# A change to a kernel

A Trainium2 kernel in raw Bass. Each change is traced through the code before it is run; then its result is given, and at the end why.

## The inputs

From the reference program:

~~~python
D_MODEL = 1024
BATCH = 1
SEQ = 512
DEPTH = 1
DEC_BATCH = 8
DEC_SEQ = 8
PAST_LEN = 4096
PAGE_SIZE = 128
D_MIX = D_MODEL
DN_HEADS = 4
DN_DK = 128
DN_DV = 128
DN_QK = DN_HEADS * DN_DK
DN_V = DN_HEADS * DN_DV
DN_CONV = 4
DN_CHUNK = 64
QKV_DIM = 2 * DN_QK + DN_V
SG_GROUPS = 4
SG_CH = (D_MIX - DN_V) // SG_GROUPS
SG_WIDTH = SG_GROUPS * SG_CH
SG_CHUNK = 128
P_IN = QKV_DIM + DN_V + 2 * DN_HEADS + 2 * SG_WIDTH
MEM_LEN = 256
MEM_HEADS = 4
MEM_HD = D_MODEL // MEM_HEADS
PEER_HEADS = 8
PEER_NKEYS = 128
PEER_NEXP = PEER_NKEYS * PEER_NKEYS
PEER_DKEY = 128
PEER_TOPK = 16
PEER_BLOCK = 128
EPS = 1e-6
kernel_name = 'hymba_deltanet_sgu_peer_step'
F32 = jnp.float32
~~~

The reference program's inputs, by name, type and shape:

~~~text
x_prompt: float32 [1, 512, 1024]
x_sample: float32 [8, 8, 1024]
state_delta: float32 [1, 8, 4, 128, 128]
state_conv: float32 [1, 8, 3, 1536]
cache_mem_k: float32 [1, 8, 256, 4, 256]
cache_mem_v: float32 [1, 8, 256, 4, 256]
mem_prompt: float32 [1, 256, 1024]
w_in: float32 [1, 1024, 3080]
conv_w: float32 [1, 4, 1536]
a_log: float32 [1, 4]
dt_bias: float32 [1, 4]
o_norm_g: float32 [1, 128]
sg_ln_g: float32 [1, 4, 128]
sg_ln_b: float32 [1, 4, 128]
sg_w: float32 [1, 4, 128, 128]
sg_b: float32 [1, 4, 128]
w_out: float32 [1, 1024, 1024]
norm_mix_g: float32 [1, 1024]
norm_mem_g: float32 [1, 1024]
mem_norm_g: float32 [1, 1024]
w_mq: float32 [1, 1024, 1024]
w_mk: float32 [1, 1024, 1024]
w_mv: float32 [1, 1024, 1024]
w_mo: float32 [1, 1024, 1024]
norm_ffn_g: float32 [1, 1024]
peer_wq: float32 [1, 1024, 1024]
peer_keys: float32 [1, 8, 2, 128, 64]
peer_u: float32 [1, 16384, 1024]
peer_v: float32 [1, 16384, 1024]
final_norm_g: float32 [1024]
~~~

## The kernel

This version passes the check below. Parts that the changes do not touch are left out, as marked.

~~~python
from contextlib import ExitStack
import numpy as np
import concourse.bass as bass
from concourse import mybir
F32 = mybir.dt.float32
F32R = mybir.dt.float32r
BF16 = mybir.dt.bfloat16
U32 = mybir.dt.uint32
ALU = mybir.AluOpType
ACT = mybir.ActivationFunctionType
AX = mybir.AxisListType.X
P = 128
D = 1024
KT = D // P
SEQ = 512
NB = 8
DS = 8
NS = NB * DS
NT = SEQ + NS
# ... lines 20 to 26 left out
PH = 8
TOPK = 16
# ... lines 29 to 40 left out
G_MIX, G_MEM, G_MEMKV, G_FFN, G_FINAL, G_O, G_N = 0, 8, 16, 24, 32, 40, 41
R_ALOG, R_DT, R_LNG, R_LNB, R_SGB, R_N = 0, 4, 8, 520, 1032, 1544
# ... lines 43 to 70 left out
class Chain:
    def __init__(self, eng, sem):
        self.eng, self.sem, self.n = eng, sem, 0
    def after(self, ins):
        self.n += 1
        ins.then_inc(self.sem, 1)
        self.eng.wait_ge(self.sem, self.n)
# ... lines 78 to 80 left out
def norm_sums(pe, cst, sq, ps, n, squares, sums, bank=0):
# ... lines 82 to 87 left out
def norm_root(act, cst, ps, n, rstd, sums, roots, bank=0):
# ... lines 89 to 91 left out
def norm_scale(dve, chain, gains, g0, x, n, rstd, out, roots, normed, follow=None):
# ... lines 93 to 107 left out
WHOLE = [(0, 0, HALF), (1, HALF, HALF)]
class SplitTiles:
    def __init__(self, nc, ctx, sem, name, first=None):
        sb = lambda n, s, dt=F32: ctx.enter_context(nc.sbuf_tensor(name + n, s, dt))
        self.raw = sb("w_raw", [P, 3, KT, P])
        if first is None:
            hi, lo = sb("w_hi", [P, 2, KT, P], F32R), sb("w_lo", [P, 2, KT, P], F32R)
            self.hi, self.lo = [hi[:, 0], hi[:, 1]], [lo[:, 0], lo[:, 1]]
        else:
            self.hi, self.lo = ([nc.alloc_sbuf_tensor_at(name + n, [P, KT, P], F32R, offset=first + i * 4 * D)[:, :, :]]
                                for i, n in enumerate(("w_hi0", "w_lo0")))
        self.loaded = [sem(f"{name}w_loaded{i}") for i in range(3)]
        self.high, self.low, self.used = sem(name + "w_high"), sem(name + "w_low"), sem(name + "w_used")
# ... lines 121 to 138 left out
    def products(self, pe, m, ps, slot, xhi, xlo, chunks=WHOLE, parts=None):
        pe.wait_ge(self.low, m + 1)
        for k in range(KT):
            if parts is not None:
                pe.wait_ge(parts, k + 1)
            for n, (w, x) in enumerate(((self.hi, xhi), (self.hi, xlo), (self.lo, xhi))):
                for bank, c, size in chunks:
                    mm = pe.matmul(ps[:, 2 * slot + bank, 0:size], w[m % 2][:, k, :], x[:, k, c:c + size],
                                   start=(k == 0 and n == 0), stop=(k == KT - 1 and n == 2))
        mm.then_inc(self.used, 1)
# ... lines 149 to 156 left out
def mixer_inputs(nc, io, sem, hT, cst, gains, rows, ps, cT, zT, vv, gate):
    with ExitStack() as ctx:
        def sb(name, shape, dt=F32):
            return ctx.enter_context(nc.sbuf_tensor("in_" + name, shape, dt))
# ... lines 161 to 163 left out
        rstd = sb("rstd", [P, 2, NT])
# ... lines 165 to 176 left out
        made, taken = sem("in_made"), sem("in_taken")
# ... lines 178 to 186 left out
        ITEMS = [("tile", 0), ("ab", 0)] + [("tile", m) for m in range(1, 13)]
# ... lines 188 to 193 left out
        place = {item: i for i, item in enumerate(ITEMS)}
# ... lines 195 to 373 left out
def mixer_core(nc, io, sem, cst, gains, rows, ps, cT, zT, vv, gate, tiles, stored):
    NTILE = len(TILES)
    with ExitStack() as ctx:
        def sb(name, shape, dt=F32):
            return ctx.enter_context(nc.sbuf_tensor("dl_" + name, shape, dt))
# ... lines 379 to 402 left out
        rstd = sb("rstd", [P, 2, 512])
# ... lines 404 to 760 left out
        def _(dve):
# ... lines 762 to 782 left out
            def products(i):
                t0, n = TILES[i]
                dve.wait_ge(act_b, i + 1)
                dve.wait_ge(prep_mm, i + 1)
                dve.tensor_tensor(cT[:, 0:4, t0:t0 + n], cT[:, 0:4, t0:t0 + n], egr[i % 2][:, :, 0:n], ALU.mult
                                  ).then_inc(dve_e, 1)
                d = dec[i % 2][0:n, :, 0:n]
                m = cst[0:n, C_INCL:C_INCL + n] if n == P else cst[0:n, C_INCLS:C_INCLS + n]
                chain.after(dve.tensor_tensor(d, d, over(m, 1, H), ALU.mult))
                dve.tensor_tensor(QK[0:n, i, :, 0:n], hn(4, n, n), d, ALU.mult)
                chain.after(dve.tensor_tensor(MT[0:n, i, :, 0:n], hn(3, n, n), d, ALU.mult))
                dve.tensor_tensor(MT[0:n, i, :, 0:n], MT[0:n, i, :, 0:n], hn(1, n, n), ALU.mult)
                dve.tensor_tensor(kd[0:n, i], hn(6, P, n), last(ecols[0:n, i, 2, :].unsqueeze(2), P),
                                  ALU.mult).then_inc(prep_done, 1)
# ... lines 797 to 951 left out
def memory_attention(nc, io, sem, hT, cst, gains, ps):
# ... lines 953 to 958 left out
    with ExitStack() as ctx:
        def sb(name, shape, dt=F32):
            return ctx.enter_context(nc.sbuf_tensor("at_" + name, shape, dt))
# ... lines 962 to 967 left out
        qT = sb("qT", [P, KT, NT])
# ... lines 969 to 974 left out
        rstd, rstd_m = prob[:, 0].rearrange("p h m -> p (h m)"), prob[:, 1, 0]
# ... lines 976 to 978 left out
        tiles = SplitTiles(nc, ctx, sem, "at_")
# ... lines 980 to 985 left out
        taken, mv_turned, mv_taken = sem("at_taken"), sem("at_mv_turned"), sem("at_mv_taken")
        cache_loaded = [sem(f"at_cache_loaded{i}") for i in range(RING)]
        cache_used = sem("at_cache_used")
        scores, maxed, exped, scaled = sem("at_scores"), sem("at_maxed"), sem("at_exped"), sem("at_scaled")
        turned, turned_out, mixed = sem("at_turned"), sem("at_turned_out"), sem("at_mixed")
# ... lines 991 to 996 left out
        def _(sp):
# ... lines 998 to 1014 left out
            for m in range(QUERY + 3):
# ... lines 1016 to 1018 left out
                if m == KT + 4:
                    sp.wait_ge(taken, KT)
# ... lines 1021 to 1034 left out
        def _(pe):
            norm_sums(pe, cst, mvT, ps, MEM, squares_m, sums_m)
            for m in range(MEMORY):
                if m >= 4:
                    pe.wait_ge(taken, m - 3)
# ... lines 1040 to 1043 left out
            def turn_values(half, bank):
                pe.wait_ge(taken, KT + 4 * half + 4)
# ... lines 1046 to 1051 left out
            for m in range(MEMORY, QUERY):
                if m < MEMORY + 2:
                    pe.wait_ge(taken, 2 * (m - MEMORY) + MEMORY - 2)
                elif m == MEMORY + 2:
                    pe.wait_ge(mv_taken, 4)
                elif m >= MEMORY + 4:
                    pe.wait_ge(taken, m - 3)
# ... lines 1059 to 1061 left out
            pe.wait_ge(taken, QUERY)
            def score(i):
# ... lines 1064 to 1066 left out
                if i < LAST:
# ... lines 1068 to 1071 left out
                    mm.then_inc(scores, 1)
# ... lines 1073 to 1082 left out
            def turn(i):
                n = TILES[i][1]
                pe.wait_ge(scaled, i + 1)
                if i:
                    pe.wait_ge(turned_out, i)
# ... lines 1088 to 1091 left out
                mm.then_inc(turned, 1)
            def mix(i):
                pe.wait_ge(turned_out, i + 1)
# ... lines 1095 to 1134 left out
        def _(act):
# ... lines 1136 to 1142 left out
            for m in range(QUERY):
                tiles.split_high(act, m + 2)
                act.wait_ge(tiles.used, m + 1)
                if m < MEMORY:
                    dst = mkT if m < KT else mvT
                    act.copy(dst[:, m % KT], ps[:, m % 4, 0:MEM]).then_inc(taken, 1)
                else:
                    act.copy(in2(qT[:, m - MEMORY]), pair(ps, m, NT)).then_inc(taken, 1)
                if m < KT:
                    act.activation(qT[:, m, :], hT[:, m, :], ACT.Square).then_inc(squares, 1)
                elif m < MEMORY:
                    if m == KT:
                        norm_root(act, cst, ps, NT, rstd, sums, roots, 4)
                    elif KT + 2 <= m < KT + 6:
                        for k in range(2 * (m - KT - 2), 2 * (m - KT - 1)):
                            act.wait_ge(normed, k + 1)
                            act.copy(nhi[:, k, :], qT[:, k, :]).then_inc(high, 1)
            def turn_out(i):
                n = TILES[i][1]
                act.wait_ge(turned, i + 1)
                if i >= 2:
                    act.wait_ge(mixed, i - 1)
                act.copy(probT[:, i % 2, :, 0:n].rearrange("p (a j) n -> p a j n", a=2),
                         ps[:, 2:4, :].rearrange("p a (j n) -> p a j n", j=4)[:, :, :, 0:n]).then_inc(turned_out, 1)
            def mix_high(i):
                t0, n = TILES[i]
                bank = 4 if i < LAST else 6
                if i == LAST:
                    act.wait_ge(cache_used, 2 * NB)
                    act.copy(mixed_s.rearrange("p (a n) -> p a n", a=2), ps[0:NS, 4:6, :]).then_inc(sample_out, 1)
# ... lines 1173 to 1175 left out
            for i in range(len(TILES) + 2):
                if i < len(TILES):
                    n = TILES[i][1]
                    act.wait_ge(maxed, i + 1)
                    if i >= 2:
                        act.wait_ge(turned, i - 1)
# ... lines 1182 to 1193 left out
        def _(dve):
# ... lines 1195 to 1217 left out
            dve.wait_ge(taken, QUERY)
            for b in range(2):
                mask(b, qT[:, :, SEQ:NT])
            for i in range(len(TILES) + 2):
# ... lines 1222 to 1225 left out
                if i < len(TILES):
                    n = TILES[i][1]
                    s = small[0:n, i % 2]
                    if i < LAST:
                        dve.wait_ge(scores, i + 1)
# ... lines 1231 to 1241 left out
                if i == LAST + 2:
                    dve.wait_ge(turned_out, LAST + 1)
# ... lines 1244 to 1248 left out
            for m in range(KT):
                dve.wait_ge(tiles.used, QUERY + m + 1)
                dve.tensor_tensor(in2(hT[:, m]), in2(hT[:, m]), pair(ps, m, NT), ALU.add).then_inc(added, 1)
ND = 384
DT = ND // P
G0 = ND
NG = 2 * P
X0 = NT - NG
PICKS = PH * TOPK
SPICKS = PICKS // 2
NPICK = PICKS + SPICKS
LOWEST = -3.0e38
class Gather:
    FIXED = 5
    SLOTS = 7
    def __init__(self, nc, ctx, sem, hT):
        sb = lambda n, s, dt=F32: ctx.enter_context(nc.sbuf_tensor("ga_" + n, s, dt))
        self.ring = sb("ring", [P, self.FIXED, 2 * D])
        h_flat = hT[:, :, :].rearrange("p k n -> p (k n)")
        self.slots = [self.ring[:, i] for i in range(self.FIXED)] + \
                     [h_flat[:, i * 2 * D:(i + 1) * 2 * D] for i in range(self.SLOTS - self.FIXED)]
        self.flat = self.ring[:, :, :].rearrange("p a b -> p (a b)")
        self.x = sb("x", [P, 2, D])
        self.idx = sb("idx", [P, NPICK], U32)
        self.gate = sb("gate", [P, NPICK])
        self.dot = sb("dot", [P, NPICK])
        self.act = sb("act", [P, NPICK])
        self.weight = sb("weight", [P, NPICK])
        self.landed = [sem(f"ga_landed{i}") for i in range(self.SLOTS)]
        self.dots, self.gelus, self.weights, self.summed = (sem("ga_dots"), sem("ga_gelus"), sem("ga_weights"),
                                                            sem("ga_summed"))
# ... lines 1280 to 1293 left out
    def weigh(self, act, n):
# ... lines 1295 to 1297 left out
        act.activation(self.weight[:, n:n + 1], self.act[:, n:n + 1], ACT.Copy,
                       scale=self.gate[:, n:n + 1]).then_inc(self.weights, 1)
    def add(self, dve, n, acc):
# ... lines 1301 to 1303 left out
        if n == PICKS:
            ins = dve.tensor_scalar(acc, self.v(n), self.weight[:, n:n + 1], None, ALU.mult)
        else:
            ins = dve.scalar_tensor_tensor(out=acc, in0=self.v(n), scalar=self.weight[:, n:n + 1], in1=acc,
                                           op0=ALU.mult, op1=ALU.add)
# ... lines 1309 to 1316 stand in the diff
        nT, qT = (gather.flat[:, i * KT * NT:(i + 1) * KT * NT].rearrange("p (k n) -> p k n", k=KT) for i in range(2))
# ... lines 1318 to 1325 stand in the diff
        taken, low, g_high, g_low = sem("ps_taken"), sem("ps_low"), sem("ps_g_high"), sem("ps_g_low")
# ... lines 1327 to 1333 stand in the diff
        block = ctx.enter_context(nc.Block())
        @block.sync
        def _(sp):
            w = io["peer_wq"].rearrange("(k p) c -> p k c", p=P)
            for m in range(KT):
                tiles.load(sp, m, w[:, :, m * P:(m + 1) * P])
                if m == 3:
                    sp.wait_ge(keys_zero, 1)
                    sp.dma_start(kbd[0:64, :, 0:NKEY], io["keysT"][0:64]).then_inc(keys_loaded, 16)
                    sp.dma_start(kbd[64:P, :, NKEY:2 * NKEY], io["keysT"][64:P]).then_inc(keys_loaded, 16)
            sp.dma_start(io["saved"], hT[:, :, :]).then_inc(saved, 16)
            sp.wait_ge(saved, 16)
        @block.gpsimd
        def _(pool):
            pool.memset(kbd[:, :, :], 0.0).then_inc(keys_zero, 1)
            pool.memset(qS[:, :, :], 0.0).then_inc(q_zero, 1)
            for m in range(KT):
                tiles.split_low(pool, m)
# ... lines 1352 to 1388 stand in the diff
                    mm = pe.transpose(ps[:, 4 + 2 * i + k // 4, (k % 4) * P:(k % 4 + 1) * P],
                                      nS[:, k, :] if i else nT[:, k, G0:G0 + P], ident)
                mm.then_inc(turned, 1)
            pe.wait_ge(turned_out, 2)
            for k in range(KT):
                mm = pe.transpose(ps[:, 6 + k // 4, (k % 4) * P:(k % 4 + 1) * P], hT[:, k, G0:G0 + P], ident)
            mm.then_inc(acc_ready, 1)
        @block.scalar
        def _(act):
            norm_squares(act, hT, nT, squares)
            tiles.split_high(act, 0)
            norm_root(act, cst, ps, NT, rstd, sums, roots)
            tiles.split_high(act, 1)
            for k in range(KT):
# ... lines 1403 to 1418 stand in the diff
            def lows(k):
                dve.wait_ge(high, k + 1)
                dve.tensor_tensor(xlo[:, k, :], nT[:, k, 0:ND], xhi[:, k, :].bitcast(F32), ALU.subtract
                                  ).then_inc(low, 1)
                dve.wait_ge(g_high, k + 1)
                dve.tensor_tensor(glo[:, k, :], nT[:, k, X0:NT], ghi[:, k, :].bitcast(F32), ALU.subtract
                                  ).then_inc(g_low, 1)
            norm_scale(dve, chain, gains, G_FFN, hT, NT, rstd, nT, roots, normed, lows)
# ... lines 1427 to 1454 stand in the diff
        self.w = flat[:, 0:8 * ND].rearrange("p (s b t) -> p s b t", s=2, b=4)
        self.g = flat[:, 8 * ND:16 * ND].rearrange("p (s k b t) -> p s k b t", s=2, k=ND // 32, b=4)
        self.v = flat[:, 16 * ND:16 * ND + 2 * D].rearrange("p (e d) -> p e d", e=2)
        self.w_loaded = [sem(f"po_w_loaded{i}") for i in range(2)]
        self.g_loaded = [sem(f"po_g_loaded{i}") for i in range(2)]
        self.v_loaded = [sem(f"po_v_loaded{i}") for i in range(2)]
        self.h_stored = [sem(f"ex_h_stored{i}") for i in range(2)]
    def load_w(self, sp, io, q):
        for c in range(2):
            sp.wait_ge(self.h_stored[c], 16 * (q + 1))
        sp.dma_start(self.w[:, q % 2], io["acts"][q]).then_inc(self.w_loaded[q % 2], 16)
# ... lines 1466 to 1472 stand in the diff
            return ctx.enter_context(nc.sbuf_tensor("ex_" + name, shape, dt))
        u = sb("u", [P, 3, KT, P])
# ... lines 1475 to 1483 stand in the diff
        power = sb("power", [P, 2, PICKS], U32)
        wheref = ps[:, 3, 0:PH * 2 * TOPK].rearrange("p (h q a) -> p h q a", q=2, a=TOPK)
        digits = ps[:, 2, 0:TOPK + 1]
        picks = sb("picks", [P, DT, 3, PICKS])
        drops = sb("drops", [P, DT * PICKS])
        gpick = sb("gpick", [P, 2, PICKS])
        total = sb("total", [P, 2, DT * PH])
        pickT = sb("pickT", [P, 3, ND])
# ... lines 1492 to 1500 stand in the diff
        h_stored = output.h_stored
        seq, chosen, dropped, exps, gated = (sem("ex_seq"), sem("ex_chosen"), sem("ex_dropped"), sem("ex_exps"),
                                             sem("ex_gated"))
        turned, turned_out = sem("ex_turned"), sem("ex_turned_out")
# ... lines 1505 to 1510 left out
        def _(sp):
# ... lines 1512 to 1522 left out
            sp.dma_start(output.v[:, :, :], io["peer_v"].rearrange("(p e) d -> p e d", p=P)[:, 0:2, :]
                         ).then_inc(output.v_loaded[0], 16)
        @block.gpsimd
        def _(pool):
            def rest(j):
                pool.wait_ge(high, j + 1)
                if j >= 3:
                    pool.wait_ge(products, j - 2)
                pool.tensor_tensor(ulo[:, j % 3], u[:, j % 3], uhi[:, j % 3].bitcast(F32), ALU.subtract
                                   ).then_inc(low, 1)
# ... lines 1533 to 1539 stand in the diff
            for j in range(NKEY + 1):
                x = j - FIRST_SPREAD
                if 0 < x < QUADS // PER_STEP:
                    pool.wait_ge(hots, PER_STEP * (x + 1))
                if 0 < x <= QUADS // PER_STEP:
                    rest(j + 1)
                if j + 2 < NKEY and not 0 <= x < QUADS // PER_STEP:
# ... lines 1547 to 1554 left out
        def _(act):
            def first(j):
                act.wait_ge(u_loaded[j % 3], 16 * (j // 3 + 1))
                if j >= 3:
                    act.wait_ge(products, j - 2)
                act.copy(uhi[:, j % 3], u[:, j % 3]).then_inc(high, 1)
# ... lines 1561 to 1574 left out
            at = {}
# ... lines 1576 to 1579 left out
            for j in range(NKEY + 1):
                if j >= 1:
                    act.wait_ge(products, j)
# ... lines 1583 to 1587 left out
                if j + 2 < NKEY:
                    first(j + 2)
                if j % 2 == 0 and j:
# ... lines 1591 to 1597 stand in the diff
                    act.wait_ge(dropped, 2)
                    act.activation(drops[:, :], drops[:, :], ACT.Exp).then_inc(exps, 1)
                if j == FIRST_SPREAD:
                    scale(0)
                    scale(1)
                for x in range(PER_STEP):
                    q = PER_STEP * (j - FIRST_SPREAD) + x
# ... lines 1605 to 1615 left out
        def _(pe):
# ... lines 1617 to 1624 left out
            for j in range(NKEY):
                if j == FIRST_SPREAD:
                    pe.wait_ge(gated, 2)
                    for t in range(DT):
                        if t >= 2:
                            pe.wait_ge(turned_out, t - 1)
                        for q in range(3):
                            mm = pe.transpose(ps[:, 2 + t % 2, q * P:(q + 1) * P], picks[:, t, q, :], ident)
                        mm.then_inc(turned, 1)
                    pe.wait_ge(turned_out, DT)
# ... lines 1635 to 1637 left out
                for k in range(KT):
# ... lines 1639 to 1641 left out
                    if k == KT - 1:
                        mm.then_inc(products, 1)
# ... lines 1644 to 1647 left out
        def _(dve):
            done = 0
            dve.memset(idle[:, :], 0.0)
            dve.tensor_copy(digits, cst[:, C_IOTA:C_IOTA + TOPK + 1])
            def after(ins, search=False):
                nonlocal done
                done += 1
                ins.then_inc(seq, 1)
                dve.wait_ge(seq, done)
                if search:
                    dve.tensor_copy(idle[:, 0:1], idle[:, 1:2])
            iota = cst[:, C_IOTA:C_IOTA + P]
            x3 = bank_pair(ps, 4)
            acc = bank_pair(ps, 6)
            def pick(n):
                gather.product(dve, n, x3)
# ... lines 1664 to 1690 stand in the diff
                                            last(b4[:, :, 0, a0:a0 + na].unsqueeze(3), nb),
                                            over(b4[:, :, 1, 0:nb], 2, na), ALU.add)
                after(ins)
                between(3)
                for c in range(nh):
# ... lines 1696 to 1714 left out
                dve.tensor_scalar(c3[:, 0], flat, TOPK - 1, TOPK, ALU.bitwise_and, ALU.bitwise_or)
# ... lines 1716 to 1719 left out
                after(dve.tensor_tensor(c3[:, 2], c3[:, 0], p2[:, 0].bitcast(F32), ALU.mult))
                dve.tensor_scalar(c3[:, 0], c3[:, 2], 4, None, ALU.logical_shift_right)
# ... lines 1722 to 1728 stand in the diff
                    after(dve.tensor_tensor(eq, last(p2[:, q].bitcast(F32).unsqueeze(2), TOPK),
                                            over(digits[:, 1 - q:1 - q + TOPK], 1, nj), ALU.is_equal))
                    after(dve.tensor_tensor(e4, e4, over(wheref[:, 0:nh, q, :], 2, TOPK), ALU.mult))
                    after(dve.tensor_reduce(out[:, q, 0:nj], eq, AX, ALU.add))
                    between(6 + q)
            def nothing(i):
                return None
            heads = lambda ap: ap.rearrange("p (h a) -> p h a", a=TOPK)
# ... lines 1737 to 1746 stand in the diff
                dve.wait_ge(exps, k)
# ... lines 1748 to 1762 stand in the diff
            after(dve.tensor_reduce(total[:, 0, :], d3, AX, ALU.add))
            after(dve.reciprocal(total[:, 1, :], total[:, 0, :]))
            dve.tensor_tensor(picks[:, :, 2, :].rearrange("p i (h a) -> p i h a", a=TOPK),
                              d3.rearrange("p (i h) a -> p i h a", h=PH),
                              last(total[:, 1, :].rearrange("p (i h) -> p i h", h=PH).unsqueeze(3), TOPK),
                              ALU.mult).then_inc(gated, 1)
            for n in range(EARLY - 2, EARLY):
                pick(n)
            for t in range(DT):
                dve.wait_ge(turned, t + 1)
                dve.tensor_copy(pickT[:, :, t * P:(t + 1) * P],
                                ps[:, 2 + t % 2, 0:3 * P].rearrange("p (q t) -> p q t", q=3)).then_inc(turned_out, 1)
            dve.wait_ge(turned_out, DT)
            for q in range(QUADS):
# ... lines 1777 to 1782 left out
                if q % PER_STEP == PER_STEP - 1:
                    pick(EARLY + q // PER_STEP)
            for n in range(LOOP_PICKS - LATE, LOOP_PICKS):
# ... lines 1786 to 1792 stand in the diff
        def sb(name, shape, dt=F32):
            return ctx.enter_context(nc.sbuf_tensor("po_" + name, shape, dt))
        v_late = sb("v", [P, 2, D])
        v_pairs = [first.v, v_late]
        v = lambda e: v_pairs[e // 2 % 2][:, e % 2]
        vhi = sb("vhi", [P, 4, D], F32R)
        vlo = sb("vlo", [P, 4, D], F32R)
        w, g_sb = first.w, first.g
# ... lines 1801 to 1808 stand in the diff
        h_loaded, gain_loaded = sem("po_h_loaded"), sem("po_gain_loaded")
        v_high, v_low, weighted, w_high, w_low = (sem("po_v_high"), sem("po_v_low"), sem("po_weighted"),
                                                  sem("po_w_high"), sem("po_w_low"))
        products, whole = sem("po_products"), sem("po_whole")
# ... lines 1813 to 1828 left out
        def _(sp):
# ... lines 1830 to 1840 left out
            for e in range(NKEY):
                if e == 1:
                    for c in range(2):
                        sp.wait_ge(first.h_stored[c], 16 * (NKEY // 4))
                if e in (1, 3, 5, 7):
                    k = e - 1
                    sp.dma_start(hC[:, k:k + 2, 0:ND], io["saved"][:, k:k + 2, 0:ND]).then_inc(h_loaded, 16)
                    sp.dma_start(hC[:, k:k + 2, ND:HC], io["saved"][:, k:k + 2, SEQ:NT]).then_inc(h_loaded, 16)
                if e == 19:
                    sp.dma_start(gain[:, :], io["final_g"].partition_broadcast(P)).then_inc(gain_loaded, 16)
# ... lines 1851 to 1864 left out
        def root(act, i):
            n = size_of(i)
            if i == 0:
                act.wait_ge(gather.summed, PICKS)
# ... lines 1869 to 1873 left out
            act.activation(stat[0:n, 1, i:i + 1], stat[0:n, 0, i:i + 1], ACT.Sqrt, bias=cst[0:n, C_EPS:C_EPS + 1],
                           scale=1.0 / D).then_inc(roots, 1)
        @block.scalar
        def _(act):
            def high(e):
                act.wait_ge(v_loaded[e // 2 % 2], 16 * (e // 4 + 1))
                if e >= 4:
                    act.wait_ge(products, e - 3)
                act.copy(vhi[:, e % 4], v(e)).then_inc(v_high, 1)
            def first_w(q):
                act.wait_ge(weighted, q + 1)
                if q >= 2:
                    act.wait_ge(products, 4 * q - 4)
                act.copy(whi[:, q % 2], w[:, q % 2]).then_inc(w_high, 1)
# ... lines 1888 to 1903 left out
        def _(pe):
            for e in range(NKEY):
# ... lines 1906 to 1916 left out
                if e < NKEY - 1:
                    mm.then_inc(products, 1)
# ... lines 1919 to 1924 left out
            pe.wait_ge(gather.summed, NPICK)
# ... lines 1926 to 1934 left out
        def _(dve):
# ... lines 1936 to 1951 left out
            def scale(i):
# ... lines 1953 to 1956 left out
                dve.scalar_tensor_tensor(out=out_of(i)[0:n, :], in0=src_of(i)[0:n, :], scalar=stat[0:n, 2, i:i + 1],
                                         in1=gain[0:n, :], op0=ALU.mult, op1=ALU.mult).then_inc(normed, 1)
# ... lines 1959 to 1982 left out
def build(nc, io):
    with ExitStack() as ctx:
        def sb(name, shape, dt=F32):
            return ctx.enter_context(nc.sbuf_tensor(name, shape, dt))
        held = []
        def sem(name):
            held.append(nc.alloc_semaphore(name=name))
            return held[-1]
# ... lines 1991 to 1994 left out
        ps = ctx.enter_context(nc.psum_tensor("ps", [P, 8, 512], F32))
        hT = sb("hT", [P, KT, NT])
        cst = sb("cst", [P, C_N])
        gains = sb("gains", [P, G_N])
        with ExitStack() as mixer:
            rows = mixer.enter_context(nc.sbuf_tensor("rows", [P, R_N], F32))
# ... lines 2001 to 2004 left out
            gate = mixer.enter_context(nc.sbuf_tensor("gate", [P, 5, 8], F32))
            mixer_inputs(nc, io, sem, hT, cst, gains, rows, ps, cT, zT, vv, gate)
            tiles = SplitTiles(nc, mixer, sem, "ou_", v_place)
            stored = sem("dl_stored")
            mixer_core(nc, io, sem, cst, gains, rows, ps, cT, zT, vv, gate, tiles, stored)
            mixer_output(nc, io, sem, hT, ps, cT, tiles, stored)
        free_semaphores()
        memory_attention(nc, io, sem, hT, cst, gains, ps)
# ... lines 2013 to 2026 stand in the diff
def token_major(a):
    return np.ascontiguousarray(a.transpose(2, 1, 0).reshape(a.shape[2], -1))
def layouts(x):
    g = lambda a: np.asarray(a).reshape(-1, P).T
    return {
        "xT": feature_major(np.concatenate([np.asarray(x["x_prompt"]).reshape(SEQ, D),
                                            np.asarray(x["x_sample"]).reshape(NS, D)])),
# ... lines 2034 to 2062 left out
    io = {n: nc.dram_tensor("in_" + n, list(a.shape), F32, kind="ExternalInput").ap() for n, a in arrays.items()}
# ... lines 2064 to 2089 left out
~~~

## The check

Each version is built for the chip and then run in the instruction-level simulator with its race detector on. The run must end, and the outputs must be finite and agree with the reference within bounds. A version can fail by a data race, a semaphore race, a deadlock, NaN or inf, wrong values, a read of memory that it has not written, or a refusal by the build. The simulator fills memory that was never written with NaN and refuses most reads of bytes that still belong to an earlier tile.

## Change 1, to the kernel above

~~~diff
--- before.py
+++ after.py
@@ -1309,8 +1309,45 @@
         ins.then_inc(self.summed, 1)
 def bank_pair(ps, b):
     return ps[:, b:b + 2, :].rearrange("p a n -> p (a n)")
-def peer_scores(nc, io, sem, hT, cst, gains, ps, xhi, xlo, scores, gather):
-    CHUNKS = 2 * DT + 3
+FOUND_HEADS = 7
+class Found:
+    def __init__(self, nc, ctx, sem):
+        place = ctx.enter_context(nc.sbuf_tensor("found", [P, 2, 16 * DT + 24, TOPK], F32))
+        self.place = place[:, :, :, :].rearrange("p q r a -> p (q r a)")
+        self.best = place[:, 0]
+        self.where = place[:, 1].bitcast(U32)
+        self.idle = ctx.enter_context(nc.sbuf_tensor("found_idle", [P, 2], F32))
+        self.seq, self.done = sem("found_seq"), 0
+    def after(self, dve, ins):
+        self.done += 1
+        ins.then_inc(self.seq, 1)
+        dve.wait_ge(self.seq, self.done)
+        dve.tensor_copy(self.idle[:, 0:1], self.idle[:, 1:2])
+    def stage(self, dve, scores, pairs, between=None):
+        rows = [r + q for r in pairs for q in range(2)]
+        best, where = self.best, self.where
+        for r in rows:
+            ins = dve.max(best[:, r, 0:8], scores[:, r, :])
+        self.after(dve, ins)
+        if between:
+            between(0)
+        for r in rows:
+            ins = dve.max_index(where[:, r, 0:8], best[:, r, 0:8], scores[:, r, :])
+        self.after(dve, ins)
+        for r in rows:
+            ins = dve.match_replace(scores[:, r, :], best[:, r, 0:8], scores[:, r, :], LOWEST)
+        self.after(dve, ins)
+        if between:
+            between(1)
+        for r in rows:
+            ins = dve.max(best[:, r, 8:16], scores[:, r, :])
+        self.after(dve, ins)
+        if between:
+            between(2)
+        for r in rows:
+            ins = dve.max_index(where[:, r, 8:16], best[:, r, 8:16], scores[:, r, :])
+        self.after(dve, ins)
+def peer_scores(nc, io, sem, hT, cst, gains, ps, xhi, xlo, scores, gather, found):
     with ExitStack() as ctx:
         def sb(name, shape, dt=F32):
             return ctx.enter_context(nc.sbuf_tensor("ps_" + name, shape, dt))
@@ -1318,8 +1355,8 @@
         ghi = sb("ghi", [P, KT, NG], F32R)
         glo = sb("glo", [P, KT, NG], F32R)
         nS = sb("nS", [P, KT, P])
-        qS = sb("qS", [P, PH, P])
-        rstd = sb("rstd", [P, NT])
+        qS = gather.x[:, 1, :].rearrange("p (h t) -> p h t", h=PH)
+        rstd = gather.x[:, 0, 0:NT]
         tiles = SplitTiles(nc, ctx, sem, "ps_")
         kbd = sb("kbd", [P, PH, 2 * NKEY])
         squares, sums, roots, normed = sem("ps_squares"), sem("ps_sums"), sem("ps_roots"), sem("ps_normed")
@@ -1327,7 +1364,7 @@
         keys_zero, keys_loaded = sem("ps_keys_zero"), sem("ps_keys_loaded")
         score_mm, score_out, high, dve_seq = (sem("ps_score_mm"), sem("ps_score_out"), sem("ps_high"),
                                               sem("ps_dve_seq"))
-        doubled, q_zero, q_doubled = sem("ps_doubled"), sem("ps_q_zero"), sem("ps_q_doubled")
+        doubled, q_zero = sem("ps_doubled"), sem("ps_q_zero")
         turned, turned_out, acc_ready, saved = (sem("ps_turned"), sem("ps_turned_out"), sem("ps_acc_ready"),
                                                 sem("ps_saved"))
         ident = cst[:, C_ID:C_ID + P]
@@ -1352,37 +1389,39 @@
         @block.tensor
         def _(pe):
             norm_sums(pe, cst, nT, ps, NT, squares, sums)
-            for m in range(KT):
-                if m >= 4:
-                    pe.wait_ge(taken, m - 3)
+            def products(m):
+                if m >= 2:
+                    pe.wait_ge(taken, m - 1)
                 pe.wait_ge(tiles.low, m + 1)
                 for k in range(KT):
                     if m == 0:
                         pe.wait_ge(low, k + 1)
                         pe.wait_ge(g_low, k + 1)
                     for n, (w, x, g) in enumerate(((tiles.hi, xhi, ghi), (tiles.hi, xlo, glo), (tiles.lo, xhi, ghi))):
-                        pe.matmul(ps[:, 2 * (m % 4), 0:X0], w[m % 2][:, k, :], x[:, k, 0:X0],
+                        pe.matmul(ps[:, 2 * (m % 2), 0:X0], w[m % 2][:, k, :], x[:, k, 0:X0],
                                   start=(k == 0 and n == 0), stop=(k == KT - 1 and n == 2))
-                        mm = pe.matmul(ps[:, 2 * (m % 4) + 1, 0:NG], w[m % 2][:, k, :], g[:, k, :],
+                        mm = pe.matmul(ps[:, 2 * (m % 2) + 1, 0:NG], w[m % 2][:, k, :], g[:, k, :],
                                        start=(k == 0 and n == 0), stop=(k == KT - 1 and n == 2))
                 mm.then_inc(tiles.used, 1)
-            pe.wait_ge(taken, KT)
-            pe.wait_ge(keys_loaded, 32)
-            for c in range(CHUNKS):
-                if c >= 4:
-                    pe.wait_ge(score_out, c - 3)
-                for x in range(4):
-                    out = ps[:, 2 * (c % 4) + x // 2, (x % 2) * 256:(x % 2 + 1) * 256]
-                    if c < CHUNKS - 1:
-                        h = 4 * (c % 2) + x
-                        mm = pe.matmul(out, qT[:, h, (c // 2) * P:(c // 2 + 1) * P], kbd[:, h, :], start=True, stop=True)
-                    else:
-                        if x == 0:
-                            pe.wait_ge(q_doubled, 1)
-                        pe.matmul(out, qS[:, x, :], kbd[:, x, :], start=True, stop=False)
-                        mm = pe.matmul(out, qS[:, 4 + x, :], kbd[:, 4 + x, :], start=False, stop=True)
+            def head_scores(h):
+                pe.wait_ge(taken, h + 1)
+                if h == 0:
+                    pe.wait_ge(keys_loaded, 32)
+                else:
+                    pe.wait_ge(score_out, h)
+                for t in range(DT + 1):
+                    mm = pe.matmul(ps[:, 6 + t // 2, (t % 2) * 256:(t % 2 + 1) * 256], qT[:, h, t * P:(t + 1) * P],
+                                   kbd[:, h, :], start=True, stop=True)
+                if h >= 4:
+                    pe.matmul(ps[:, 5, 0:256], qS[:, h - 4, :], kbd[:, h - 4, :], start=True, stop=False)
+                    mm = pe.matmul(ps[:, 5, 0:256], qS[:, h, :], kbd[:, h, :], start=False, stop=True)
                 mm.then_inc(score_mm, 1)
-            pe.wait_ge(score_out, CHUNKS - 1)
+            products(0)
+            for m in range(1, KT):
+                products(m)
+                head_scores(m - 1)
+            head_scores(PH - 1)
+            pe.wait_ge(score_out, PH)
             pe.wait_ge(doubled, 1)
             for i in range(2):
                 for k in range(KT):
@@ -1403,16 +1442,29 @@
                 act.wait_ge(normed, k + 1)
                 act.copy(xhi[:, k, :], nT[:, k, 0:ND]).then_inc(high, 1)
                 act.copy(ghi[:, k, :], nT[:, k, X0:NT]).then_inc(g_high, 1)
+            def take_scores(h):
+                act.wait_ge(score_mm, h + 1)
+                ins = act.copy(scores[:, 0:16 * (DT + 1), :].rearrange("p (t r) k -> p t r k", r=16)[:, :, 2 * h:2 * h + 2, :],
+                               ps[:, 6:8, :].rearrange("p a (t r k) -> p (a t) r k", t=2, r=2))
+                if h >= 4:
+                    r = 16 * (DT + 1) + 2 * (h - 4)
+                    ins = act.copy(scores[:, r:r + 2, :].rearrange("p r k -> p (r k)"), ps[:, 5, 0:256])
+                ins.then_inc(score_out, 1)
+            act.wait_ge(q_zero, 1)
             for m in range(KT):
                 if m + 2 < KT:
                     tiles.split_high(act, m + 2)
                 act.wait_ge(tiles.used, m + 1)
-                act.copy(qT[:, m, 0:X0], ps[:, 2 * (m % 4), 0:X0])
-                act.copy(qT[:, m, X0:NT], ps[:, 2 * (m % 4) + 1, 0:NG]).then_inc(taken, 1)
-            for c in range(CHUNKS):
-                act.wait_ge(score_mm, c + 1)
-                act.copy(scores[:, 8 * c:8 * c + 8, :].rearrange("p (a x) k -> p a (x k)", a=2),
-                         ps[:, 2 * (c % 4):2 * (c % 4) + 2, :]).then_inc(score_out, 1)
+                act.copy(qT[:, m, 0:X0], ps[:, 2 * (m % 2), 0:X0])
+                s = NS * (m // 4)
+                act.copy(qS[:, m, s:s + NS], ps[:, 2 * (m % 2) + 1, NG - NS:NG])
+                act.copy(qT[:, m, X0:NT], ps[:, 2 * (m % 2) + 1, 0:NG]).then_inc(taken, 1)
+                if m:
+                    take_scores(m - 1)
+            take_scores(PH - 1)
+            for i in range(2):
+                act.wait_ge(turned, i + 1)
+                act.copy(gather.x[:, i, :], bank_pair(ps, 4 + 2 * i)).then_inc(turned_out, 1)
         @block.vector
         def _(dve):
             chain = Chain(dve, dve_seq)
@@ -1427,28 +1479,23 @@
             dve.wait_ge(normed, KT)
             dve.tensor_copy(nS[:, :, :].rearrange("p k (a n) -> p k a n", a=2), over(nT[:, :, SEQ:NT], 2, 2)
                             ).then_inc(doubled, 1)
-            dve.wait_ge(q_zero, 1)
-            dve.wait_ge(taken, KT)
-            dve.tensor_copy(qS[:, 0:4, 0:NS], qT[:, 0:4, SEQ:NT])
-            dve.tensor_copy(qS[:, 4:8, NS:P], qT[:, 4:8, SEQ:NT]).then_inc(q_doubled, 1)
-            for i in range(2):
-                dve.wait_ge(turned, i + 1)
-                dve.tensor_copy(gather.x[:, i, :], bank_pair(ps, 4 + 2 * i)).then_inc(turned_out, 1)
-FIRST_SPREAD = 85
+            for h in range(FOUND_HEADS):
+                dve.wait_ge(score_out, h + 1)
+                found.stage(dve, scores, [16 * t + 2 * h for t in (DT, 0, 1)] + ([16 * (DT + 1) + 2 * (h - 4)] if h >= 4 else []))
+FIRST_SPREAD = 58
 PER_STEP = 3
 QUADS = ND // 4
-EARLY = 48
-LATE = 20
+EARLY = 36
+LATE = 34
 LOOP_PICKS = EARLY + QUADS // PER_STEP + LATE
 SLOTS = 72
+FIRST_PICK = 13
 def pick_step(n):
-    if n < EARLY - 2:
-        return 20 + 4 * n // 3
     if n < EARLY:
-        return FIRST_SPREAD - 1
+        return min(FIRST_PICK + 11 * n // 9, FIRST_SPREAD - 1)
     if n < LOOP_PICKS - LATE:
         return FIRST_SPREAD + n - EARLY
-    return FIRST_SPREAD + QUADS // PER_STEP + (n - LOOP_PICKS + LATE) // 2
+    return FIRST_SPREAD + QUADS // PER_STEP + 9 * (n - LOOP_PICKS + LATE) // 8
 class Firsts:
     def __init__(self, sem, scores):
         flat = scores[:, :, :].rearrange("p c k -> p (c k)")
@@ -1466,7 +1513,7 @@
     def load_g(self, sp, io, q):
         sp.dma_start(self.g[:, q % 2], io["gates"].rearrange("k p e t -> p k e t")[:, :, 4 * q:4 * q + 4, :]
                      ).then_inc(self.g_loaded[q % 2], 16)
-def peer_experts(nc, io, sem, cst, ps, xhi, xlo, scores, gather, output):
+def peer_experts(nc, io, sem, cst, ps, xhi, xlo, scores, gather, found, output):
     NG_QUADS = 8
     with ExitStack() as ctx:
         def sb(name, shape, dt=F32):
@@ -1475,9 +1522,6 @@
         uhi = sb("uhi", [P, 3, KT, P], F32R)
         ulo = sb("ulo", [P, 3, KT, P], F32R)
         h = sb("h", [P, 2, 2, ND])
-        best = sb("best", [P, 16, TOPK])
-        where = sb("where", [P, 16, TOPK], U32)
-        lookup = sb("lookup", [P, TOPK, PICKS])
         top = sb("top", [P, PH, TOPK])
         topi = sb("topi", [P, PH, TOPK], U32)
         code = sb("code", [P, 3, PICKS], U32)
@@ -1492,9 +1536,9 @@
         idle = sb("idle", [P, 2])
         s_flat = scores[:, :, :].rearrange("p c k -> p (c k)")
         spread = [s_flat[:, i * 32 * P:(i + 1) * 32 * P].rearrange("p (e t) -> p e t", t=32) for i in range(2)]
-        l_flat = lookup[:, :, :].rearrange("p a j -> p (a j)")
+        l_flat = s_flat[:, 16 * DT * P:16 * (DT + 1) * P]
         cand = l_flat[:, 0:PH * SLOTS].rearrange("p (h c) -> p h c", h=PH)
-        quads = [l_flat[:, 0:1024], l_flat[:, 1024:2048], s_flat[:, 64 * P:72 * P]]
+        quads = [found.place[:, 0:1024], found.place[:, 1024:2048], s_flat[:, 64 * P:72 * P]]
         hot = [x.rearrange("p (i t k) -> p i t k", i=2, t=4) for x in quads]
         u_loaded = [sem(f"ex_u_loaded{i}") for i in range(3)]
         high, low, products, gelus = sem("ex_high"), sem("ex_low"), sem("ex_products"), sem("ex_gelus")
@@ -1533,7 +1577,7 @@
             at = {}
             for n in range(LOOP_PICKS + 4):
                 before = n - gather.SLOTS
-                step = 13 if before < 0 else pick_step(min(before + 2, LOOP_PICKS - 1)) + 1
+                step = 8 if before < 0 else pick_step(min(before + 2, LOOP_PICKS - 1)) + 1
                 at.setdefault(min(step, NKEY), []).append(n)
             rest(0)
             rest(1)
@@ -1591,7 +1635,7 @@
                     act.wait_ge(gelus, j)
                     c = (j // 2 - 1) % 2
                     act.dma_start(io["acts"][(j - 2) // 4, :, 2 * c:2 * c + 2, :], h[:, c]).then_inc(h_stored[c], 16)
-                if j == pick_step(0) - 1:
+                if j == FIRST_PICK - 2:
                     act.wait_ge(dropped, 1)
                     act.activation(gather.gate[:, :], gather.gate[:, :], ACT.Exp).then_inc(exps, 1)
                 if j == FIRST_SPREAD - 2:
@@ -1664,27 +1708,8 @@
                 if n >= 2:
                     gather.add(dve, n - 2, acc)
             def select(row, nh, drop, out, between):
-                s = scores[:, row:row + 2 * nh, :]
                 nj = nh * TOPK
-                for c in range(2 * nh):
-                    ins = dve.max(best[:, c, 0:8], s[:, c, :])
-                after(ins, True)
-                between(0)
-                for c in range(2 * nh):
-                    ins = dve.max_index(where[:, c, 0:8], best[:, c, 0:8], s[:, c, :])
-                after(ins, True)
-                for c in range(2 * nh):
-                    ins = dve.match_replace(s[:, c, :], best[:, c, 0:8], s[:, c, :], LOWEST)
-                after(ins, True)
-                between(1)
-                for c in range(2 * nh):
-                    ins = dve.max(best[:, c, 8:16], s[:, c, :])
-                after(ins, True)
-                between(2)
-                for c in range(2 * nh):
-                    ins = dve.max_index(where[:, c, 8:16], best[:, c, 8:16], s[:, c, :])
-                after(ins, True)
-                b4 = best[:, 0:2 * nh, :].rearrange("p (h q) a -> p h q a", q=2)
+                b4 = found.best[:, row:row + 2 * nh, :].rearrange("p (h q) a -> p h q a", q=2)
                 dve.memset(cand[:, 0:nh, 65:SLOTS], LOWEST)
                 for a0, na, nb, c0 in ((0, 1, 16, 0), (1, 2, 8, 16), (3, 4, 4, 32), (7, 8, 2, 48), (15, 1, 1, 64)):
                     ins = dve.tensor_tensor(cand[:, 0:nh, c0:c0 + na * nb].rearrange("p h (a b) -> p h a b", a=na),
@@ -1722,7 +1747,7 @@
                 after(dve.tensor_scalar(c3[:, 1], c3[:, 2], TOPK - 1, None, ALU.bitwise_and))
                 dve.tensor_copy(p2[:, 0].bitcast(F32), c3[:, 0])
                 after(dve.tensor_tensor(p2[:, 1].bitcast(F32), c3[:, 1], p2[:, 1].bitcast(F32), ALU.mult))
-                dve.tensor_copy(wheref[:, 0:nh], where[:, 0:2 * nh, :].rearrange("p (h q) a -> p h q a", q=2))
+                dve.tensor_copy(wheref[:, 0:nh], found.where[:, row:row + 2 * nh, :].rearrange("p (h q) a -> p h q a", q=2))
                 eq = l_flat[:, 0:nj * TOPK].rearrange("p (j a) -> p j a", a=TOPK)
                 e4 = eq.rearrange("p (h j) a -> p h j a", h=nh)
                 for q in range(2):
@@ -1737,10 +1762,13 @@
             def list_rows(c0, n):
                 dve.scalar_tensor_tensor(out=gather.idx[:, c0:c0 + n], in0=gpick[:, 0, 0:n], scalar=float(NKEY),
                                          in1=gpick[:, 1, 0:n], op0=ALU.mult, op1=ALU.add).then_inc(chosen, 1)
+            SAMPLE = 16 * (DT + 1)
+            found.stage(dve, scores, [16 * DT + 2 * h for h in range(FOUND_HEADS, PH)] +
+                        [SAMPLE + 2 * (h - 4) for h in range(FOUND_HEADS, PH)])
             select(16 * DT, PH, heads(gather.gate[:, 0:PICKS]), gpick, nothing)
             list_rows(0, PICKS)
             dve.wait_ge(chosen, 1)
-            select(16 * DT + 16, PH // 2, heads(gather.gate[:, PICKS:NPICK]), gpick, nothing)
+            select(SAMPLE, PH // 2, heads(gather.gate[:, PICKS:NPICK]), gpick, nothing)
             list_rows(PICKS, SPICKS)
             dve.tensor_copy(idle[:, 0:1], idle[:, 1:2]).then_inc(dropped, 1)
             def norm_gates(d, nh, out, k):
@@ -1748,15 +1776,21 @@
                 after(dve.tensor_reduce(total[:, 0, 0:nh], d, AX, ALU.add))
                 after(dve.reciprocal(total[:, 1, 0:nh], total[:, 0, 0:nh]))
                 dve.tensor_tensor(out, d, last(total[:, 1, 0:nh].unsqueeze(2), TOPK), ALU.mult).then_inc(gated, 1)
-            def between(t, i):
-                if t == 0 and i == 0:
-                    g = heads(gather.gate[:, :])
-                    norm_gates(g, NPICK // TOPK, g, 1)
-                if t < DT - 1 or i < 7:
-                    for x in range(2):
-                        pick(16 * t + 2 * i + x)
+            at = [0]
+            def two_picks(i):
+                for n in range(at[0], min(at[0] + 2, EARLY - 2)):
+                    pick(n)
+                at[0] = min(at[0] + 2, EARLY - 2)
+            found.stage(dve, scores, [16 * t + 2 * h for t in range(2) for h in range(FOUND_HEADS, PH)])
+            g = heads(gather.gate[:, :])
+            norm_gates(g, NPICK // TOPK, g, 1)
+            two_picks(0)
             for t in range(DT):
-                select(16 * t, PH, heads(drops[:, t * PICKS:(t + 1) * PICKS]), picks[:, t], lambda i: between(t, i))
+                if t == 2:
+                    found.stage(dve, scores, [16 * t + 2 * h for h in range(PH)], two_picks)
+                select(16 * t, PH, heads(drops[:, t * PICKS:(t + 1) * PICKS]), picks[:, t], two_picks)
+            for n in range(at[0], EARLY - 2):
+                pick(n)
             dve.tensor_copy(idle[:, 0:1], idle[:, 1:2]).then_inc(dropped, 1)
             dve.wait_ge(exps, 2)
             d3 = heads(drops[:, :])
@@ -1786,7 +1820,7 @@
                 pick(n)
             for n in range(LOOP_PICKS - 2, LOOP_PICKS):
                 gather.add(dve, n, acc)
-def peer_output(nc, io, sem, cst, ps, scores, gather, first):
+def peer_output(nc, io, sem, cst, ps, scores, gather, found, first):
     GROUPS = NKEY // 4
     HC = ND + NS
     with ExitStack() as ctx:
@@ -1801,8 +1835,7 @@
         whi = sb("whi", [P, 2, 4, ND], F32R)
         hC = sb("hC", [P, KT, HC])
         wlo = sb("wlo", [P, 2, 4, ND], F32R)
-        acc_s = sb("acc_s", [P, D])
-        gain = sb("gain", [P, D])
+        acc_s, gain = found.place[:, 0:D], found.place[:, D:2 * D]
         y3 = sb("y3", [P, D])
         stat = sb("stat", [P, 3, 5])
         v_loaded, hg_loaded, gg_loaded = first.v_loaded, first.w_loaded, first.g_loaded
@@ -2013,14 +2046,15 @@
         free_semaphores()
         with ExitStack() as peer:
             gather = Gather(nc, peer, sem, hT)
+            found = Found(nc, peer, sem)
             scores = peer.enter_context(nc.sbuf_tensor("scores", [P, 16 * DT + 24, NKEY], F32))
             with ExitStack() as dense:
                 xhi = dense.enter_context(nc.sbuf_tensor("xhi", [P, KT, ND], F32R))
                 xlo = dense.enter_context(nc.sbuf_tensor("xlo", [P, KT, ND], F32R))
                 first = Firsts(sem, scores)
-                peer_scores(nc, io, sem, hT, cst, gains, ps, xhi, xlo, scores, gather)
-                peer_experts(nc, io, sem, cst, ps, xhi, xlo, scores, gather, first)
-            peer_output(nc, io, sem, cst, ps, scores, gather, first)
+                peer_scores(nc, io, sem, hT, cst, gains, ps, xhi, xlo, scores, gather, found)
+                peer_experts(nc, io, sem, cst, ps, xhi, xlo, scores, gather, found, first)
+            peer_output(nc, io, sem, cst, ps, scores, gather, found, first)
 def feature_major(a):
     a = np.asarray(a)
     return np.ascontiguousarray(a.T.reshape(-1, P, a.shape[0]).transpose(1, 0, 2))
~~~

### Trace

1. The diff in order.
 - `Found`: new SBUF `found` [P,2,72,16] and `found_idle` [P,2], semaphore `found_seq`, a five-pass `stage`.
 - `peer_scores`: `qS` and `rstd` move into `gather.x`; `q_doubled` goes.
 - PE: products on banks 0-3, head scores on banks 5-7, interleaved.
 - ACT: `take_scores`, copies into `qS`, and the `gather.x` copies, formerly on DVE.
 - DVE: sample doubling removed; `found.stage` for heads 0-6.
 - Constants: FIRST_SPREAD 58, EARLY 36, LATE 34, FIRST_PICK 13, a new `pick_step`.
 - `peer_experts`: `best`, `where`, `lookup` removed; `l_flat` is scores rows 48-63; two of the three `quads` lie in `found.place`; `select` loses its top-k passes over `scores`; picks go through `two_picks`.
 - `peer_output`: `acc_s` and `gain` lie in `found.place`.

2. Product banks. `products(m)` writes banks 2*(m%2) and +1. For m=2 it waits `taken` >= 1, so ACT has emptied banks 0 and 1; for m=7 it waits `taken` >= 6, so tile 5 is out of banks 2 and 3. At m=0 the norm sums in banks 0 and 1 have been consumed, because `low` follows `normed`, which follows `roots`. This closes.

3. Score banks. `head_scores(h)` writes 6 + t//2 for t=0..3, and bank 5 when h >= 4. For h > 0 it waits `score_out` >= h, which `take_scores(h-1)` raises on its last copy. The `start` groups sharing a bank are single matmuls on disjoint columns. The Trainium skill's PSUM page says `first_mm` clears bits and not data, so the neighbours keep their sums. Bank 5 has one two-matmul group with nothing between. The final transposes on banks 4-7 follow `pe.wait_ge(score_out, PH)`. This closes.

4. Could ACT and PE block each other? ACT at m=1 splits tile 3, waits `used` >= 2, raises `taken` to 2 and waits `score_mm` >= 1. PE has issued products 0 and 1, then head 0, which needs `taken` 1 and `keys_loaded` 32. At m=4, ACT waits `used` 5; PE issues products 4 before head 3, and tile 4 was split high at ACT's m=2. Head 3 needs `taken` 4 and `score_out` 3, both from ACT's m=3. At the end `take_scores(7)` meets head 7. The key DMAs depend on tile loads and `keys_zero` only. No cycle appears here.

5. Score rows. ACT writes rows 16t+2h and 16t+2h+1, shape [P,4,2,128], from banks 6-7 viewed as (a t)=4, r=2, k=128. The old row was 8c+2x+q with c=2t+h//4, which is the same row. Sample rows are 64+2(h-4), pairing `qS[h-4]` with `qS[h]` as before. Heads 0-3 fill `qS` columns 0-63 and heads 4-7 fill 64-127, from bank columns 192-255, which are tokens 512-575. Values agree.

6. The alias of `qS` and `rstd` on `gather.x`. `qS` needs 8*128 = 1024 floats and `rstd` 576, so both fit. Pool's memset precedes ACT by `act.wait_ge(q_zero, 1)`. ACT overwrites `gather.x` after `turned`, which follows `doubled` (DVE is past `normed`) and `score_out` 8 (PE has finished `qS`). This closes.

7. `Found.after`, a new name, so its bytes need a writer. It ends with `dve.tensor_copy(self.idle[:, 0:1], self.idle[:, 1:2])`. It reads column 1 of `found_idle`. Who writes column 1? `__init__` only allocates it with `nc.sbuf_tensor("found_idle", [P, 2], F32)`; the copy itself writes only column 0. Can a caller fill it? DVE's body in `peer_scores` is printed whole: `Chain`, `lows`, `norm_scale`, the wait on `normed`, the `nS` copy, and the loop `found.stage(...)`. None touches `found.idle`. `dve.memset(idle[:, :], 0.0)` in `peer_experts` fills a different tile, `ex_idle`, and in a later block. Unchanged hidden lines cannot name `found`, which does not exist before the change. `found.place` is a separate allocation.
 So the first `stage` call, h=0, performs five `max`-family passes, and after the first pass reads 4 bytes per partition that nothing has written under this tile. The bytes are either never written or left by a tile of an earlier phase. The copied value is used nowhere, so results do not depend on it, but the check refuses the read itself.

8. Does anything earlier fail, such as space? In `peer_scores` the growth is 9216 + 8 bytes for `Found`, less 4096 for `qS` and 2304 for `rstd`. The printed tiles sum to hT 18432, ring 40960, x 8192, five lists 3840, scores 36864, xhi/xlo 24576, ghi/glo 16384, nS 4096, SplitTiles 28672, kbd 8192 and found 9224: 199432 bytes, against about 212992 usable. `cst` and `gains` remain to be added; `cst` is left out, and 13.5 KB stays for them. No refusal is shown.

9. `l_flat` and `quads`. `cand` (576 floats) and `eq` (2048) sit in rows 48-63. The stage for head 7 of block 3 ends with a wait before `select` overwrites these rows, and `select` now reads only `found.best` and `found.where`. Stages for blocks 0-2 use rows 0-47. `spread` and `output.v` overlap rows 48-63 too, but `spread` also overlaps block 2's rows, so it already had to follow selection; its writers are left out. `quads` take 2048 of 2304 floats in `found`. `acc_s` and `gain` take the same 2048 in the next block. Nothing fails in the printed lines.

10. Coverage of top-k: block 3, blocks 0 and 1, heads 0-6 in `peer_scores`, head 7 in `peer_experts`; block 2 wholly there; sample rows 64, 66, 68 early and 70 late. All 72 rows are found before they are selected.

11. The pick schedule. `pick_step(34)` = 13 + 374//9 = 54 and `pick_step(35)` = 55, so the cap of 57 is not reached. The old steps for the last two early picks were FIRST_SPREAD-1, after ACT's second Exp at FIRST_SPREAD-2. Now that Exp stands at 56, while DVE's `pick(34)` and `pick(35)` still follow `dve.wait_ge(exps, 2)`. If ACT waits for dot 34 at step 54, before step 56, ACT and DVE wait on each other. The ACT lines that use `pick_step` are left out, so this remains a possible hang. It lies in `peer_experts`, later than step 7.

12. Weighing. The unwritten read of `found_idle` column 1 occurs on every schedule, at the first `found.stage` in `peer_scores`, before any `peer_experts` instruction. The possible hang of step 11 ranks second. The PSUM and alias changes hold. The forecast is a refused read of memory that was never written.

Verdict before the run: it reads memory that it has not written, or goes out of bounds (chance of passing: 5 in 100).

### Result

The version read memory that it had not written, or went out of bounds.

~~~text
RuntimeError: Attempt to read data for sbuf tensor found_idle (id: 78) accessed memory that's potentially conflicting with
  - at_mkT (line 961, 
~~~

## Trying a fix

Step 7 found this fault: `found_idle` in the message is the tile whose column 1 `Found.after` reads unwritten, and `at_mkT`, at line 961, is an earlier tile on those bytes. The message is cut after that line number. A write on DVE before the first `found.stage` is needed.

~~~diff
--- before.py
+++ after.py
@@ -1480,4 +1480,5 @@
             dve.tensor_copy(nS[:, :, :].rearrange("p k (a n) -> p k a n", a=2), over(nT[:, :, SEQ:NT], 2, 2)
                             ).then_inc(doubled, 1)
+            dve.memset(found.idle[:, :], 0.0)
             for h in range(FOUND_HEADS):
                 dve.wait_ge(score_out, h + 1)
~~~

The memset gives both columns of `found_idle` an owner and a value. The first `dve.max` pass follows it, and `Found.after` waits for that pass on `found_seq` before it reads column 1. No space or semaphore is added. The main risk is older: picks 34 and 35 stand at steps 54 and 55, before ACT's second Exp at step 56, so the hang of step 11 may now show. Chance of passing: 50 in 100.

The patched version deadlocked.

~~~text
DeadlockException: Deadlock detected!
simulate(): machine quiescent with 47 timeline(s) still parked — deadlock:
  core 0 I-11924: parked on DeviceAcquire { device: Engine { engine: PE, component: WAIT_STAGE }, role: OTHER, parts: DeviceParts { mask: 65535, mode: 0 } }
  core 0 I-11924: parked on SemWait { wait: SyncWait { sync_type: semaphore, id: 152, ant_name: Some("ex_gelus"), wait_mode: sem_ge_imm, wait_value: Some(55), wait_reg: None }, receive_overhead_ns: 29 }
  core 0 I-11925: parked on DeviceAcquire { device: Engine { engine: PE, component: WAIT_STAGE }, role: OTHER, parts: DeviceParts { mask: 65535, mode: 0 } }
  core 0 I-11926: parked on DeviceAcquire { device: Engine { engine: PE, component: WAIT_STAGE }, role: OTHER, parts: DeviceParts { mask: 65535, mode: 0 } }
[cut]
~~~

### A second try, on top of the first

The first fault is gone and another one that it hid now shows. The cut message has PE parked on `ex_gelus` >= 55, so ACT has stopped before its 55th expert gelu. The new `pick_step` sets picks 34 and 35 at 13 + 374//9 = 54 and 13 + 385//9 = 55, while ACT issues the second Exp at j = FIRST_SPREAD - 2 = 56. DVE computes those two dots only after `dve.wait_ge(exps, 2)`. ACT likely waits for dot 34 in a left-out line near step 54, so neither engine advances. The change removed the branch that put the last two early picks at FIRST_SPREAD - 1, and its `min` against 57 never binds. The repair tried here is to put both after the Exp. Moving the Exp forward instead would demand `dropped` 2 before the earlier picks are served.

~~~diff
--- before.py
+++ after.py
@@ -1493,6 +1493,8 @@
 FIRST_PICK = 13
 def pick_step(n):
+    if n < EARLY - 2:
+        return FIRST_PICK + 11 * n // 9
     if n < EARLY:
-        return min(FIRST_PICK + 11 * n // 9, FIRST_SPREAD - 1)
+        return FIRST_SPREAD - 1
     if n < LOOP_PICKS - LATE:
         return FIRST_SPREAD + n - EARLY
~~~

Pick 33 stays at step 53 and needs no second Exp; picks 34 and 35 move to 57, after the Exp at 56, and pick 36 stays at 58, so the steps never fall. Pool's loads 39 and 40 move to step 58, in the arrangement that the passing kernel had. The last late pick is at 90 + 297//8 = 127, inside the loop. What remains is a fault in the later steps or in `peer_output` that neither run has reached. Chance of passing: 77 in 100.

The patched version passed the check.

The pass confirms that both faults are gone: the memset satisfies the checker, and the second patch cures the hang. The patched version was not run on a chip. ACT's wait rests on left-out lines. The patch gives up the earlier steps 54 and 55 for two picks. The objection to moving the Exp is too broad: pick 33 stands at 53, so `j == FIRST_SPREAD - 4`, step 54, could also mend it, if step 54's picks follow the Exp.

## Why change 1 failed

The first rule is the check's own: most reads of bytes that still belong to an earlier tile are refused, that of the copy in `Found.after` among them. In the kernel before the change the spacer copy used the `idle` of `peer_experts`, which `dve.memset(idle[:, :], 0.0)` filled first; the new spacer tile came without such a line. By the code, a chip would copy stale bits into an unused word, so only the checker objects.

The second rule is that an in-order engine must not wait for a result that needs a signal it gives only later. Before the change, `pick_step` held the last two early picks at `FIRST_SPREAD - 1`, one step after the Exp.

The trace in hindsight. The forecast was right, and step 7 decided it. The byte sum of step 8 recounts to 199432, and the message comes from a run, so the refused build it weighed did not occur.

Step 11 named the second fault as a possible hang. The first try's run deadlocked, and the patched version, which differs from it only in moving picks 34 and 35 to step 57 and Pool's loads 39 and 40 to step 58, passed. Together they bear step 11 out. Its ranking in step 12 was right as well: the refused read comes first, in `peer_scores`, and hid the hang.

To carry over. When a helper is moved into a new class with its own scratch tile, check that the initialising write moved with it, even for a spacer copy whose value nobody uses. When a schedule formula is rewritten, check that a special case it drops did not keep two engines from waiting on each other.
